# A change to a kernel

A Trainium2 kernel in Tile for eight cores. Each change is traced through the code before it is run; then its result is given, and at the end why.

## The inputs

From the reference program:

~~~python
D_MODEL = 1024
BATCH = 1
SEQ = 512
DEPTH = 1
HEAD_DIM = 64
GDN_HEADS = 6
GDN_CONV = 4
GDN_CHUNK = 64
GDN_WIDTH = GDN_HEADS * HEAD_DIM
NSA_HEADS = 6
NSA_KV_HEADS = 2
NSA_GROUP = NSA_HEADS // NSA_KV_HEADS
NSA_WIDTH = NSA_HEADS * HEAD_DIM
NSA_KV_WIDTH = NSA_KV_HEADS * HEAD_DIM
CMP_LEN = 32
CMP_STRIDE = 16
CMP_HIDDEN = 256
SEL_BLOCK = 64
SEL_TOPK = 16
WINDOW = 512
Q_BLOCK = 128
FORCED_SCORE = 1e4
POOL_WINDOWS = (2, 4, 8, 16)
POOL_GROUP_DIM = 64
POOL_WIDTH = 4 * POOL_GROUP_DIM
D_MIX = GDN_WIDTH + NSA_WIDTH + POOL_WIDTH
IN_SPLITS = (3 * GDN_WIDTH, GDN_WIDTH, GDN_HEADS, GDN_HEADS, NSA_WIDTH, 6 * NSA_KV_WIDTH, 3 * NSA_HEADS, POOL_WIDTH)
D_IN = 3 * GDN_WIDTH + GDN_WIDTH + GDN_HEADS + GDN_HEADS + NSA_WIDTH + 6 * NSA_KV_WIDTH + 3 * NSA_HEADS + POOL_WIDTH
D_FF = 4 * D_MODEL
EPS = 1e-6
kernel_name = "hymba_gdn_nsa_pool_hybrid"
~~~

The reference program's inputs, by name, type and shape, before any split over the cores:

~~~text
x: bfloat16 [1, 512, 1024]
norm_mix: bfloat16 [1, 1024]
w_in: bfloat16 [1, 1024, 2974]
conv_w: bfloat16 [1, 4, 1152]
a_log: bfloat16 [1, 6]
dt_bias: bfloat16 [1, 6]
gdn_norm: bfloat16 [1, 64]
nsa_q_norm: bfloat16 [1, 64]
nsa_k_norm: bfloat16 [1, 3, 64]
cmp_pos: bfloat16 [1, 2, 32, 64]
cmp_w1: bfloat16 [1, 2, 2048, 256]
cmp_w2: bfloat16 [1, 2, 256, 64]
pool_w: bfloat16 [1, 4, 64, 64]
pool_scale: bfloat16 [1, 256]
w_out: bfloat16 [1, 1024, 1024]
norm_ffn: bfloat16 [1, 1024]
w_ffn1: bfloat16 [1, 1024, 4096]
w_ffn2: bfloat16 [1, 4096, 1024]
~~~

## The kernel

This version passes the check below. Parts that the changes do not touch are left out, as marked.

~~~python
import numpy as np
import ml_dtypes
from concourse import mybir
import concourse.bass as bass
AX = ("core_a", "core_b", "hbm")
RG = [list(range(8))]
BF = mybir.dt.bfloat16
F16 = mybir.dt.float16
F32 = mybir.dt.float32
AF = mybir.ActivationFunctionType
OP = mybir.AluOpType
AL = mybir.AxisListType
NEG = -1.0e30
NTAB = 576 + 264
NCT = 128 + 384 + 64 + 64 + 128 + 64 + 64 + 64 + 128 + 128
def input_shard_spec():
    return {"w_ffn1": (None, None, AX), "w_ffn2": (None, AX, None)}
def _tables():
    p = np.arange(128)
    b = ml_dtypes.bfloat16
    i64 = np.arange(64)
    s, c = i64[:, None], i64[None, :]
# ... lines 23 to 28 left out
    def put(m):
        nonlocal o
        ct[0:m.shape[0], o:o + m.shape[1]] = m
        o += m.shape[1]
# ... lines 33 to 35 left out
        for hf in range(2):
# ... lines 37 to 53 left out
        pc = np.zeros((128, 132), np.float32)
# ... lines 55 to 71 left out
def kernel(tc, ins, outs):
    nc = tc.nc
    V, S, G, T = nc.vector, nc.scalar, nc.gpsimd, nc.tensor
# ... lines 75 to 82 left out
    with contextlib.ExitStack() as st:
# ... lines 84 to 88 left out
        pd = st.enter_context(tc.psum_pool(name="pd", bufs=1))
        def PA(shape, dt=F32, nm="a"):
            return pa.tile(shape, dt, name=nm, tag="a")
        def PB(shape, dt=F32, nm="b"):
            return pb.tile(shape, dt, name=nm, tag="b")
        def PC(shape, dt=F32, nm="c"):
            return pc_.tile(shape, dt, name=nm, tag="c")
        def PD(shape, dt=F32, nm="d"):
            return pd.tile(shape, dt, name=nm, tag="d")
        def act(o, i, f, **k):
            return S.activation(out=o, in_=i, func=f, **k)
        E = mybir.EngineType
        st.enter_context(tc.block(schedule_with_timeline_sim=True))
        st.enter_context(tc.manual_schedule(engines={E.SP}))
        scr = sb.tile([128, 256], BF, name="scr")
        V.memset(scr[:], 0.0)
        def warm(rhs, n):
            wz = PD([128, 512], F32, "wz")
            for i in range(n):
                T.matmul(wz[:, 0:rhs.shape[-1]], lhsT=scr[:, 0:128], rhs=rhs, start=True, stop=True)
        S.preload_act_table_set("natural_log_exp_and_others")
        xin = sb.tile([128, 4, 1024], BF, name="xin", tag="TG1")
        xr = ins["x"].rearrange("o (t p) d -> p (o t) d", p=128)
        cb = sb.tile([128, 128], BF, name="cb")
        nrow = sb.tile([8, 128], BF, name="nrow")
        crow = sb.tile([36, 128], BF, name="crow")
# ... lines 115 to 120 left out
        ident = cb[:, 0:128]
        win = ins["w_in"]
        wt = sb.tile([128, 3, 8, 128], BF, name="wt", tag="TG7")
# ... lines 124 to 141 left out
        vrow = sb.tile([32, 128], BF, name="vrow")
# ... lines 143 to 149 left out
        ab = sb.tile([64, 2, 6], BF, name="ab")
        sp.dma_start(out=ab[:, 0, :], in_=ins["a_log"][0:1, :].to_broadcast([64, 6]))
        sp.dma_start(out=ab[:, 1, :], in_=ins["dt_bias"][0:1, :].to_broadcast([64, 6]))
        ct = sb.tile([128, NCT], BF, name="ct")
        sp.dma_start(out=ct[:], in_=ct_d[:, :])
        tab = sb.tile([128, NTAB], BF, name="tab")
        sp.dma_start(out=tab[:], in_=tab_d[bass.ds(pid, 1)].rearrange("o p c -> (o p) c"))
        mk = tab[:, 0:576]
        pc = tab[:, 576:840].bitcast(F32)
# ... lines 159 to 167 left out
        bones = ct[:, 1088:1216]
        prow = sb.tile([64, 128], BF, name="prow")
        sp.dma_start(out=prow[:].rearrange("p (a d) -> p a d", a=2),
                     in_=ins["cmp_pos"].rearrange("o k i d -> (o k i) d").unsqueeze(1).to_broadcast([64, 2, 64]))
        w2t = sb.tile([128, 2, 2, 64], BF, name="w2t")
        xo = sb.tile([64, 1024], BF, name="xo")
        xoT = sb.tile([128, 8, 64], BF, name="xoT")
        pw = sb.tile([128, 2, 128], BF, name="pw")
        G.memset(pw[:], 0.0)
        def load_wo(i):
            sp.dma_start(out=wo[:, 2 * i:2 * i + 2], in_=ins["w_out"][0, 256 * i:256 * i + 256].rearrange("(k p) d -> p k d", p=128))
        def load_small():
            sp.dma_start(out=w2t[:].rearrange("p c k d -> p (c k) d"), in_=ins["cmp_w2"][0].rearrange("c (k p) d -> p (c k) d", p=128))
            sp.dma_start(out=xo[:], in_=ins["x"][0, bass.ds(pid * 64, 64), :])
            for hf in range(2):
                sp.dma_start(out=pw[64 * hf:64 * hf + 64, :, 64 * hf:64 * hf + 64],
                             in_=ins["pool_w"][0, hf:4:2].rearrange("g c d -> c g d"))
        w1t = sb.tile([128, 2, 16, 256], BF, name="w1t", tag="TG4")
        wo = sb.tile([128, 8, 1024], BF, name="wo", tag="TG5")
        def load_w1(c, j):
            sp.dma_start(out=w1t[64 * j:64 * j + 64, c],
                         in_=ins["cmp_w1"][0, c, 1024 * j:1024 * j + 1024].rearrange("(i d) h -> d i h", d=64))
        load_w1(0, 0)
        eps = sb.tile([128, 1], F32, name="eps")
        V.memset(eps[:], 1e-6)
        sAs = [sb.tile([128, 8, 67], BF, name=f"sA{t}") for t in range(2)]
        for t in range(2):
            V.memset(sAs[t][:, 0, 0:3], 0.0)
        kcn = sb.tile([128, 32], BF, name="kcn")
        V.memset(kcn[:], 0.0)
        pv = V.partition_id()
        def rstd_small(o, ss, n, p=128):
            t_ = wk.tile([128, 16], F32, name="rs_t")
            w_ = o.shape[-1]
            act(t_[0:p, 0:w_], ss, AF.Ln, scale=1.0 / n, bias=eps[0:p, :])
            act(o, t_[0:p, 0:w_], AF.Exp, scale=-0.5)
        def sigm(o, i, p, shape, nm, e=None):
            act(o, i, AF.Exp, scale=-1.0)
            (e or V).tensor_scalar(out=o, in0=o, scalar1=1e18, scalar2=None, op0=OP.min)
            act(o, o, AF.Ln, bias=1.0)
            act(o, o, AF.Exp, scale=-1.0)
        front = tc.manual_schedule(engines={E.PE, E.Activation, E.DVE, E.Pool})
        front.__enter__()
        ss = sb.tile([128, 4], F32, name="ss")
        rs = sb.tile([128, 4], F32, name="rs")
        hT = sb.tile([128, 8, 512], BF, name="hT", tag="TG2")
        ncol = sb.tile([128, 8], BF, name="ncol")
        ncf = sb.tile([128, 8], F32, name="ncf")
        vcol = sb.tile([128, 32], F32, name="vcol")
        hps = {}
        def sq_act(t):
            jk = wk.tile([128, 1024], BF, name="jk")
            act(jk[:], xin[:, t, :], AF.Square, accum_out=ss[:, t:t + 1])
        def sq_dve(t):
            jk = wk.tile([128, 1024], BF, name="jk")
            V.scalar_tensor_tensor(out=jk[:], in0=xin[:, t, :], scalar=1.0, in1=xin[:, t, :],
                                   op0=OP.mult, op1=OP.mult, accum_out=ss[:, t:t + 1])
        def tr_(t):
            hps[t] = PA([128, 8, 128], BF, "hps")
            for k in range(8):
                T.transpose(hps[t][:, k, :], xin[:, t, 128 * k:128 * k + 128], ident)
        def hcp(t, e, k0=0, k1=8):
            e(out=hT[:, k0:k1, 128 * t:128 * t + 128], in_=hps[t][:, k0:k1, :])
        def wscale(e, t, k0, k1):
            e.tensor_tensor(out=wt[:, t, k0:k1, :], in0=wt[:, t, k0:k1, :],
                            in1=ncol[:, k0:k1].unsqueeze(2).to_broadcast([128, k1 - k0, 128]), op=OP.mult)
        def inproj(ps, t, ks=range(8), c0=0, c1=512, first=0, last=7):
            pv_ = ps[:].rearrange("p a b -> p (a b)") if len(ps.shape) == 3 else ps[:]
            for k in ks:
                T.matmul(pv_[:, c0:c1], lhsT=wt[:, t, k, :], rhs=hT[:, k, c0:c1], start=(k == first), stop=(k == last))
        dg = sb.tile([128, 9, 4, 128], BF, name="dg", tag="TG3")
        def diag(e, i0, i1):
            if e is S:
                for i in range(i0, i1):
                    for k in range(4):
                        act(dg[:, i, k, :], ident, AF.Copy, scale=ccol[:, 9 * k + i:9 * k + i + 1])
            else:
                n = i1 - i0
                e.tensor_tensor(out=dg[:, i0:i1], in0=ident.unsqueeze(1).unsqueeze(1).to_broadcast([128, n, 4, 128]),
                                in1=ccb[:].rearrange("p (k i) -> p i k", k=4)[:, i0:i1, :].unsqueeze(3).to_broadcast([128, n, 4, 128]),
                                op=OP.mult)
        def sacopy(t, ip):
            V.tensor_tensor(out=sAs[t][:, :, 3:67], in0=ip[:], in1=rsb[:].rearrange("p (a b) -> p a b", b=64), op=OP.mult)
            V.tensor_copy(out=sAs[t][:, 1:8, 0:3], in_=sAs[t][:, 0:7, 64:67])
        ccol = sb.tile([128, 36], F32, name="ccol")
        ccb = sb.tile([128, 36], BF, name="ccb")
        rhl = sb.tile([128, 2, 4], BF, name="rhl")
        rsb = sb.tile([128, 512], F32, name="rsb")
# ... lines 256 to 262 left out
        V.tensor_copy(out=ncol[:], in_=nps[:])
        cps = PB([128, 36], BF, "ccps")
        T.transpose(cps[:], crow[:], ident[0:36, 0:36])
        V.tensor_copy(out=ccb[:], in_=cps[:])
        hcp(1, V.tensor_copy)
        V.tensor_copy(out=ccol[:], in_=ccb[:])
        V.tensor_copy(out=ncf[:], in_=ncol[:])
# ... lines 270 to 278 left out
        psg = PC([128, 512], F32, "ipg")
        def rs_bcast(t0, t1):
            rstd_small(rs[:, t0:t1], ss[:, t0:t1], 1024)
            V.tensor_copy(out=rhl[:, 0, t0:t1], in_=rs[:, t0:t1])
            V.tensor_tensor(out=rhl[:, 1, t0:t1], in0=rs[:, t0:t1], in1=rhl[:, 0, t0:t1], op=OP.subtract)
        def rs_mm(t0, t1):
            for t in range(t0, t1):
                for i in range(2):
                    T.matmul(rbp[:, 128 * t:128 * t + 128], lhsT=rhl[:, i, t:t + 1].to_broadcast([128, 128]), rhs=ident,
                             start=(i == 0), stop=(i == 1))
            S.copy(out=rsb[:, 128 * t0:128 * t1], in_=rbp[:, 128 * t0:128 * t1])
# ... lines 290 to 305 left out
        A = [sb.tile([128, 8, 67], BF, name=f"A{t}") for t in range(2)]
        with tc.collective(replica_groups=RG, shared_outs=[a[:] for a in A], sems=2) as cc:
            i0 = cc.remote_dma_broadcast_einops(A[0][:], sAs[0][:], remote_sem=cc.sems[0], rearrange="R p S f -> S p R f")
            inproj(ip1, 1)
            T.transpose(vps[:], vrow[:], ident[0:32, 0:32])
            diag(G, 6, 7)
            diag(V, 5, 6)
            for k in range(8):
                act(wt[:, 2, k, :], wt[:, 2, k, :], AF.Copy, scale=ncf[:, k:k + 1])
            sacopy(1, ip1)
            i1 = cc.remote_dma_broadcast_einops(A[1][:], sAs[1][:], remote_sem=cc.sems[1], rearrange="R p S f -> S p R f")
            V.tensor_copy(out=vcol[:], in_=vps[:])
            diag(G, 7, 8)
            diag(G, 8, 9)
            inproj(psg, 2, range(4))
            cc.wait_inc(cc.sems[0], i0, acquire=[A[0][:]])
            cc.wait_inc(cc.sems[1], i1, acquire=[A[1][:]])
        kvs = sb.tile([128, 512], F32, name="kvs")
        al = sb.tile([64, 6], F32, name="al")
        act(al[:], ab[:, 0, :], AF.Exp)
        gqk = sb.tile([128, 3], F32, name="gqk")
        V.tensor_scalar(out=gqk[:], in0=vcol[:, 20:23], scalar1=vcol[:, 19:20], scalar2=0.125, op0=OP.mult, op1=OP.mult)
        front.__exit__(None, None, None)
        gpid = G.partition_id()
        gt = sb.tile([1, 4], BF, name="gt")
        sp.dma_start(out=gt[:, 0:1], in_=A[0][0:1, 0, 0:1])
        load_w1(0, 1), load_w1(1, 0), load_w1(1, 1)
        load_small(), load_wo(0)
        ksq = sb.tile([128, 512], BF, name="ksq")
        S8 = sb.tile([128, 8, 3, 64], BF, name="S8", tag="TG7")
        V.memset(S8[:, 0], 0.0)
        def bch(ap):
            return ap.unsqueeze(2).to_broadcast([ap.shape[0], ap.shape[1], 64])
        def bcm(ap, n=3):
            return ap.unsqueeze(1).to_broadcast([ap.shape[0], n, 64])
        def half(hf):
            return slice(64 * hf, 64 * hf + 64)
        qkv = sb.tile([128, 9, 64], BF, name="qkv")
        def conv(lo, hi, pool):
            cp = pool([128, hi - lo, 64], F32, "cp")
            for i in range(lo, hi):
                a_ = A[0][:, i] if i < 6 else A[0][:, 7] if i == 6 else A[1][:, i - 7]
                for k in range(4):
                    T.matmul(cp[:, i - lo, :], lhsT=dg[:, i, k, :], rhs=a_[:, k:k + 64], start=(k == 0), stop=(k == 3))
            return cp
        sgs = {}
        def silu_(i, cp, step):
            if step == 0:
                sgs[i] = sb.tile([128, 3, 64], F32, name=f"sg{i}")
            sg = sgs[i]
            if step == 0:
                act(sg[:], cp[:], AF.Exp, scale=-1.0)
                V.tensor_scalar(out=sg[:], in0=sg[:], scalar1=1e18, scalar2=None, op0=OP.min)
            elif step == 1:
                act(sg[:], sg[:], AF.Ln, bias=1.0)
                act(sg[:], sg[:], AF.Exp, scale=-1.0)
            else:
                V.tensor_tensor(out=qkv[:, 3 * i:3 * i + 3, :], in0=cp[:], in1=sg[:], op=OP.mult)
        kh = sb.tile([128, 3, 64], F16, name="kh")
        qh = sb.tile([128, 3, 64], F16, name="qh")
        nps_ = {}
        def l2n_(i, o, pool, step):
            x_ = qkv[:, 3 * i:3 * i + 3, :]
            if step == 0:
                sq_ = sb.tile([128, 3, 64], BF, name=f"sq{i}")
                V.tensor_tensor(out=sq_[:], in0=x_, in1=x_, op=OP.mult)
                nps_[i] = pool([128, 3, 64], F32, "np")
                T.matmul(nps_[i][:], lhsT=bones, rhs=sq_[:], start=True, stop=True)
            elif step == 1:
                nr_ = sb.tile([128, 3, 64], F32, name=f"nr{i}")
                act(nr_[:], nps_[i][:], AF.Ln, bias=eps[:])
                act(nr_[:], nr_[:], AF.Exp, scale=-0.5)
                nps_[i] = nr_
            else:
                V.tensor_tensor(out=o[:], in0=x_, in1=nps_[i][:], op=OP.mult)
        def rowsum(gp, mask, beta):
            if mask is not None:
                T.matmul(gp[:], lhsT=i2, rhs=bcm(mask), start=True, stop=False)
            for h in range(6):
                o = gp[half(h % 2), h // 2, :]
                T.matmul(o, lhsT=hl[:, 0, h:h + 1].to_broadcast([128, 64]), rhs=tri, start=(mask is None), stop=(mask is None) or (not beta and h >= 4))
                if beta:
                    T.matmul(o, lhsT=hl[:, 1, h:h + 1].to_broadcast([128, 64]), rhs=ist, start=False, stop=(h >= 4))
        def blockdiag(e, j, nm, src):
            o = sb.tile([128, 3, 2, 64], F16, name=nm)
            e.tensor_tensor(out=o[:], in0=src.unsqueeze(2).to_broadcast([128, 3, 2, 64]),
                            in1=mbd[:, j].unsqueeze(1).to_broadcast([128, 3, 2, 64]), op=OP.mult)
            return o[:].rearrange("p q a b -> p q (a b)")
        sm_ = {}
        rhs = sb.tile([128, 3, 128], F16, name="rhs")
        kd = sb.tile([128, 3, 64], F16, name="kd")
        kvt = {}
        def htr(o, i, idn):
            for j in range(3):
                for hf in range(2):
                    T.transpose(o[half(hf), j, :], i[half(hf), j, :], idn[half(hf), half(hf)])
        def kv_ev(i):
            o = (rhs[:, :, 0:64], rhs[:, :, 64:128], kd[:])[i]
            V.tensor_tensor(out=o, in0=kvt[0 if i != 0 else 1][:], in1=bch(sm_[("beta", "begx", "kds")[i]]), op=OP.mult)
        nqf = A[1][:, 5:8, 3:67]
        nsq = sb.tile([128, 3, 64], BF, name="nsq")
        qn = sb.tile([128, 3, 4, 64], BF, name="qn")
        nr = sb.tile([128, 3, 64], F32, name="nr")
        zf = A[1][:, 2:5, 3:67]
        zs = sb.tile([128, 3, 64], BF, name="zs")
        zt = sb.tile([128, 3, 64], F32, name="zt")
        zr = sb.tile([128, 3, 64], F32, name="zr")
        def z_(step):
            if step == 0:
                act(zr[:], zf, AF.Exp, scale=-1.0)
                V.tensor_scalar(out=zr[:], in0=zr[:], scalar1=1e18, scalar2=None, op0=OP.min)
            elif step == 1:
                act(zr[:], zr[:], AF.Ln, bias=1.0)
                act(zr[:], zr[:], AF.Exp, scale=-1.0)
                V.scalar_tensor_tensor(out=zs[:], in0=zf, scalar=vcol[:, 18:19], in1=zr[:], op0=OP.mult, op1=OP.mult)
            else:
                ztp = PA([128, 3, 64], BF, "ztp")
                htr(ztp, zs, ident)
                S.copy(out=zt[:], in_=ztp[:])
        gate = sb.tile([64, 6, 3], F32, name="gate")
        gg = sb.tile([128, 2, 5], F32, name="gg")
        def gates():
            ge = sb.tile([64, 18], F32, name="ge")
            act(ge[:], bg[:, 64:82], AF.Exp, scale=-1.0)
            V.tensor_scalar(out=ge[:], in0=ge[:], scalar1=1.0, scalar2=1e30, op0=OP.add, op1=OP.min)
            V.reciprocal(out=gate[:].rearrange("p a b -> p (a b)"), in_=ge[:])
            for hf in range(2):
                G.tensor_copy(out=gg[half(hf), :, 0:2], in_=gate[:, hf:6:3, 1:3])
                G.tensor_copy(out=gg[half(hf), :, 2], in_=gate[:, 2:6:3, 1 + hf])
                G.tensor_copy(out=gg[half(hf), :, 3], in_=gate[:, hf:6:3, 0])
                G.tensor_copy(out=gg[half(hf), :, 4], in_=gate[:, 2:6:3, 0])
        def q_scale(br):
            if br == 1:
                G.tensor_tensor(out=nr[:], in0=nr[:], in1=nqf, op=OP.mult)
            G.tensor_scalar(out=qn[:, br, 0:3], in0=nr[:], scalar1=gqk[:, br:br + 1], scalar2=1.0, op0=OP.mult, op1=OP.mult)
            if br == 0:
                G.tensor_copy(out=qn[:, 0, 3, :], in_=qn[:, 0, 2, :])
        VA = sb.tile([128, 2, 4, 2, 64], BF, name="VA")
        def v_tr(br):
            vp = PB([128, 4, 128], BF, "vp")
            for kt in range(4):
                T.transpose(vp[:, kt, :], B8[:, 3 + 2 * br, 128 * kt:128 * kt + 128], ident)
            (V.tensor_copy if br else S.copy)(out=VA[:, br], in_=vp[:].rearrange("p k (g d) -> p k g d", d=64))
        qkT = sb.tile([128, 3, 64], F16, name="qkT")
        GT = sb.tile([128, 3, 64], F16, name="GT")
        qd0 = sb.tile([128, 3, 64], F32, name="qd0")
        egr = sb.tile([128, 3, 64], F32, name="egr")
        def qk_a():
            gp0 = PA([128, 3, 64], F32, "gp0")
            rowsum(gp0, cm[:, 0, :], False)
            egp = PA([128, 3, 64], F32, "egp")
            rowsum(egp, None, False)
            df0 = wk.tile([128, 3, 64], F32, name="df")
            V.tensor_tensor(out=df0[:], in0=gp0[:], in1=bch(gs[:, 0, :]), op=OP.subtract)
            act(egr[:], egp[:], AF.Exp)
            act(DT[:, 0], df0[:], AF.Exp)
        def qk_b():
            kp = PA([128, 3, 64], F32, "kpq")
            for q in range(3):
                for hf in range(2):
                    T.matmul(kp[half(hf), q, :], lhsT=kh[half(hf), q, :], rhs=qh[half(hf), q, :], start=True, stop=True)
            V.scalar_tensor_tensor(out=qkT[:], in0=kp[:], scalar=0.125, in1=DT[:, 0], op0=OP.mult, op1=OP.mult)
            V.scalar_tensor_tensor(out=qd0[:], in0=qh[:], scalar=0.125, in1=egr[:], op0=OP.mult, op1=OP.mult)
        def qk_c():
            gp_ = PA([128, 3, 64], F32, "gtp")
            for q in range(3):
                for hf in range(2):
                    T.matmul(gp_[half(hf), q, :], lhsT=w[half(hf), q, :], rhs=qkT[half(hf), q, :], start=True, stop=True)
            V.tensor_tensor(out=GT[:], in0=qd0[:], in1=gp_[:], op=OP.subtract)
        yT = sb.tile([128, 8, 64], BF, name="yT")
        def pool_0():
            uw = sb.tile([128, 2, 80], F32, name="uw", tag="TG14")
            B8f = B8[:].rearrange("p r f -> p (r f)")
            for t in range(2):
                V.tensor_copy(out=uw[:, t, :], in_=B8f[:, bass.ds(pv * 64 + (6 + t) * 512 - 16, 80)])
            V.tensor_scalar(out=uw[:, :, 0:16], in0=uw[:, :, 0:16], scalar1=pc[:, 129:130], scalar2=None, op0=OP.mult)
            sws.append(uw)
        sws = []
        def pool_1(i0, i1):
            for i, sh in list(enumerate((1, 2, 4, 8)))[i0:i1]:
                prev = sws[-1]
                n_ = sb.tile([128, 2, 80], F32, name=f"sw{i}")
                lo = 2 * sh - 1
                G.tensor_tensor(out=n_[:, :, lo:80], in0=prev[:, :, lo:80], in1=prev[:, :, lo - sh:80 - sh], op=OP.add)
                sws.append(n_)
        def pool_2():
            uw, sw = sws[0], sws[1:]
            mn = sb.tile([128, 2, 64], F32, name="mn")
            for gi in range(4):
                P_ = slice(64 * (gi % 2), 64 * (gi % 2) + 64)
                G.tensor_tensor(out=mn[P_, gi // 2, :], in0=sw[gi][P_, gi // 2, 16:80],
                                in1=pc[P_, 64 * (gi // 2):64 * (gi // 2) + 64], op=OP.mult)
            mu = sb.tile([128, 2, 64], BF, name="mu")
            G.tensor_tensor(out=mu[:], in0=mn[:], in1=uw[:, :, 16:80], op=OP.subtract)
            sm_["mu"] = mu
        def pool_b():
            mu = sm_["mu"]
            pop = PA([128, 2, 64], F32, "pop")
            for t in range(2):
                T.matmul(pop[:, t, :], lhsT=pw[:, t, :], rhs=mu[:, t, :], start=True, stop=True)
            for t in range(2):
                V.tensor_scalar(out=yT[:, 6 + t, :], in0=pop[:, t, :], scalar1=vcol[:, 16 + t:17 + t], scalar2=None, op0=OP.mult)
        kc2 = sb.tile([128, 2, 2, 512], BF, name="kc2", tag="TG6")
        hp = []
        hb = sb.tile([128, 2, 2], F32, name="hb")
        hx = sb.tile([128, 2, 2, 62], F32, name="hx")
        hr = sb.tile([128, 2, 2, 62], F32, name="hr")
        hid = sb.tile([128, 2, 2, 62], BF, name="hid")
        Vm = sb.tile([128, 4, 64], BF, name="Vm")
        G.memset(Vm[:], 0.0)
        pcs = sb.tile([128, 2, 2, 32], F32, name="pcs")
        pce = sb.tile([128, 4, 32], BF, name="pce")
        pcm = sb.tile([128, 4, 32], BF, name="pcm")
        pcT = sb.tile([128, 128], BF, name="pcT")
        def c_pos():
            pp = PD([128, 64], BF, "pp")
            T.transpose(pp[:], prow[:], ident[0:64, 0:64])
            for j in range(2):
                for g in range(2):
                    V.tensor_copy(out=kc2[64 * j:64 * j + 64, :, g, 496:512],
                                  in_=pp[64 * j:64 * j + 64, :].rearrange("p (c j i) -> p c j i", c=2, j=2)[:, :, j, :])
        def c_kc():
            for g in range(2):
                for j in range(2):
                    G.tensor_copy(out=kc2[64 * j:64 * j + 64, :, g, 0:496], in_=B8[64 * g:64 * g + 64, 0:2, 16 * j:16 * j + 496])
        def c_hp(c, hh_):
            if not hp:
                hpt = PD([128, 2, 2, 64], F32, "hp")
                hp.extend(hpt[:, i] for i in range(2))
            for i0 in range(16):
                T.matmul(hp[c][:, hh_, :], lhsT=w1t[:, c, i0, 128 * hh_:128 * hh_ + 128],
                         rhs=kc2[:, c, :, :].rearrange("p g (b i) -> p g b i", i=16)[:, :, :, i0],
                         start=(i0 == 0), stop=(i0 == 15))
        def c_silu(c, step):
            hpv = hp[c]
            if step == 0:
                V.tensor_copy(out=hb[:, c], in_=hpv[:, :, 63])
                V.tensor_tensor(out=hx[:, c].rearrange("p c (g b) -> p c g b", g=2), in0=hpv.rearrange("p b (g t) -> p b g t", g=2)[:, :, :, 0:31],
                                in1=hb[:, c].unsqueeze(2).unsqueeze(3).to_broadcast([128, 2, 2, 31]), op=OP.add)
            elif step == 1:
                act(hr[:, c], hx[:, c], AF.Exp, scale=-1.0)
                V.tensor_scalar(out=hr[:, c], in0=hr[:, c], scalar1=1e18, scalar2=None, op0=OP.min)
            elif step == 2:
                act(hr[:, c], hr[:, c], AF.Ln, bias=1.0)
                act(hr[:, c], hr[:, c], AF.Exp, scale=-1.0)
            else:
                V.tensor_tensor(out=hid[:, c], in0=hx[:, c], in1=hr[:, c], op=OP.mult)
        ckt = {}
        def c_k(step):
            if step == 0:
# ... lines 556 to 560 left out
                ckt["q"] = sb.tile([128, 31], BF, name="ksq2")
                act(ckt["q"][:], kcp[:], AF.Square)
            elif step == 1:
                kssp = PA([128, 31], F32, "kssp")
                T.matmul(kssp[:], lhsT=bones, rhs=ckt["q"][:], start=True, stop=True)
                kcl = ckt["l"] = sb.tile([128, 31], F32, name="kcl")
# ... lines 567 to 570 left out
        def c_v():
            vcp = PA([128, 64], F32, "vcp")
            for b_ in range(4):
                g = b_ // 2
                for hh_ in range(2):
                    T.matmul(vcp[32 * b_:32 * b_ + 31, :], lhsT=hid[:, 1, hh_, 31 * g:31 * g + 31], rhs=w2t[:, 1, hh_, :],
                             start=(hh_ == 0), stop=(hh_ == 1))
            for b_ in range(4):
                V.tensor_copy(out=Vm[32 * b_:32 * b_ + 31, b_, :], in_=vcp[32 * b_:32 * b_ + 31, :])
        def c_score():
            for g in range(2):
                gs = slice(64 * g, 64 * g + 64)
                scp = PC([128, 2, 32], F32, "scp")
                T.matmul(scp[:], lhsT=ident, rhs=mk[:, 512:544].unsqueeze(1).to_broadcast([128, 2, 32]), start=True, stop=False)
                T.matmul(scp[:, 0, :], lhsT=qn[gs, 0, 0:2, :], rhs=kcn[gs, :], start=False, stop=False)
                T.matmul(scp[:, 1, :], lhsT=qn[gs, 0, 2:4, :], rhs=kcn[gs, :], start=False, stop=True)
                mx = wk.tile([128, 2], F32, name="mx")
                V.tensor_reduce(out=mx[:], in_=scp[:], axis=AL.X, op=OP.max)
                V.tensor_tensor(out=pcs[:, g], in0=scp[:], in1=mx[:].unsqueeze(2).to_broadcast([128, 2, 32]), op=OP.subtract)
        def c_prob():
            act(pce[:], pcs[:].rearrange("p a b c -> p (a b) c"), AF.Exp)
            V.tensor_tensor(out=pcm[:], in0=pce[:], in1=mk[:, 544:576].unsqueeze(1).to_broadcast([128, 4, 32]), op=OP.mult)
            cs = sb.tile([128, 4], F32, name="cs")
            V.tensor_reduce(out=cs[:], in_=pcm[:], axis=AL.X, op=OP.add)
            V.tensor_scalar(out=cs[:], in0=cs[:], scalar1=1e-30, scalar2=None, op0=OP.max)
            V.reciprocal(out=cs[:], in_=cs[:])
            V.tensor_tensor(out=cs[:].rearrange("p (g j) -> p g j", g=2), in0=cs[:].rearrange("p (g j) -> p g j", g=2), in1=gg[:, :, 3:5], op=OP.mult)
            V.tensor_tensor(out=pcm[:], in0=pcm[:], in1=cs[:].unsqueeze(2).to_broadcast([128, 4, 32]), op=OP.mult)
        yns = []
        def yn():
            if not yns:
                yns.append(PD([128, 3, 64], F32, "yn"))
                T.matmul(yns[0][:], lhsT=scr[:, 0:128], rhs=scr[:, 0:192], start=True, stop=False)
            return yns[0]
        def c_av():
            pctp = PC([128, 128], BF, "pctp")
            T.transpose(pctp[:], pcm[:].rearrange("p a b -> p (a b)"), ident)
            S.copy(out=pcT[:], in_=pctp[:])
            for h in range(6):
                g, t = h // 3, h % 3
                T.matmul(yn()[half(h % 2), h // 2, :], lhsT=Vm[:, 2 * g + t // 2, :], rhs=pcT[:, half(t % 2)], start=False, stop=(h >= 4))
        mkA = mk[:, 0:512]
        PTs, ut = {}, {}
        sct = [(g, ti) for g in range(2) for ti in range(3)]
        def sc_mm(i):
            g, ti = sct[i]
            gs_ = half(g)
            ut[i] = sp_ = PC([128, 512], F32, "sc")
            if ti < 2:
                T.matmul(sp_[:], lhsT=qn[gs_, 1 + ti, 0:2, :], rhs=B8[gs_, 2 + 2 * ti, :], start=True, stop=False)
            else:
                for br in range(2):
                    T.matmul(sp_[half(br), :], lhsT=qn[gs_, 1 + br, 2, :], rhs=B8[gs_, 2 + 2 * br, :], start=True, stop=False)
            T.matmul(sp_[:], lhsT=ident, rhs=mkA, start=False, stop=True)
        def sc_max(i):
            nm = sb.tile([128, 2], F32, name=f"nm{i}")
            V.tensor_reduce(out=nm[:, 0:1], in_=ut[i][:], axis=AL.X, op=OP.max, negate=True)
            ut[i] = ut[i], nm
        def sc_exp(i):
            sp_, nm = ut[i]
            pe = wk.tile([128, 512], BF, name="pe", tag="pe", bufs=3)
            act(pe[:], sp_[:], AF.Exp, bias=nm[:, 0:1], accum_out=nm[:, 1:2])
            ut[i] = pe, nm
        def sc_scale(i):
            g, ti = sct[i]
            pe, nm = ut[i]
            V.reciprocal(out=nm[:, 1:2], in_=nm[:, 1:2])
            V.tensor_scalar(out=pe[:], in0=pe[:], scalar1=nm[:, 1:2], scalar2=gg[:, g, ti:ti + 1], op0=OP.mult, op1=OP.mult)
        def sc_tr(i, e):
            pe, nm = ut[i]
            ptp = PB([128, 4, 128], BF, "ptp")
            for kt in range(4):
                T.transpose(ptp[:, kt, :], pe[:, 128 * kt:128 * kt + 128], ident)
            PT = sb.tile([128, 4, 128], BF, name=f"PT{i}")
            e(out=PT[:], in_=ptp[:])
            PTs[sct[i]] = PT
        def attend(i):
            g, ti = sct[i]
            for j in range(2):
                t, br = (j, ti) if ti < 2 else (2, j)
                h = 3 * g + t
                for kt in range(4):
                    T.matmul(yn()[half(h % 2), h // 2, :], lhsT=VA[:, br, kt, g, :], rhs=PTs[g, ti][:, kt, half(j)],
                             start=False, stop=False)
        man = tc.manual_schedule(engines={E.PE, E.Activation, E.DVE, E.Pool})
        man.__enter__()
        hpc = tc.high_priority()
        hpc.__enter__()
        bgp = PB([64, 128], BF, "bgp")
        T.transpose(bgp[:], A[0][:, 6, 3:67], ident)
        ck = conv(3, 6, PA)
        G.tensor_tensor(out=nsq[:], in0=nqf, in1=nqf, op=OP.mult)
        inproj(psg, 2, range(4, 8))
        bg = sb.tile([64, 128], F32, name="bg")
        V.tensor_copy(out=bg[:], in_=bgp[:])
        t2 = sb.tile([64, 2, 6], F32, name="t2")
        V.tensor_scalar(out=t2[:, 0, :], in0=bg[:, 0:6], scalar1=-1.0, scalar2=None, op0=OP.mult)
        V.tensor_tensor(out=t2[:, 1, :], in0=bg[:, 6:12], in1=ab[:, 1, :], op=OP.add)
        t2n = sb.tile([64, 2, 6], F32, name="t2n")
        V.scalar_tensor_tensor(out=t2n[:], in0=t2[:], scalar=-1.0, in1=t2[:], op0=OP.mult, op1=OP.min)
        silu_(1, ck, 0)
        t2e = sb.tile([64, 2, 6], F32, name="t2e")
        act(t2e[:], t2n[:], AF.Exp)
        t2l = sb.tile([64, 2, 6], F32, name="t2l")
        act(t2l[:], t2e[:], AF.Ln, bias=1.0)
        silu_(1, ck, 1)
        gates()
        V.tensor_tensor(out=kvs[:], in0=psg[:], in1=rsb[:], op=OP.mult)
        spl = sb.tile([64, 2, 6], F32, name="spl")
        V.scalar_tensor_tensor(out=spl[:], in0=t2[:], scalar=0.0, in1=t2l[:], op0=OP.max, op1=OP.add)
        gb = sb.tile([64, 2, 6], F32, name="gb")
        V.scalar_tensor_tensor(out=gb[:, 0, :], in0=spl[:, 1, :], scalar=-1.0, in1=al[:], op0=OP.mult, op1=OP.mult)
        V.tensor_scalar(out=gb[:, 1, :], in0=spl[:, 0, :], scalar1=-1.0, scalar2=None, op0=OP.mult)
        hl = sb.tile([128, 2, 6], BF, name="hl")
        V.tensor_copy(out=hl[0:64], in_=gb[:])
        silu_(1, ck, 2)
        V.tensor_tensor(out=hl[64:128], in0=gb[:], in1=hl[0:64], op=OP.subtract)
        act(ksq[:], kvs[:], AF.Square)
        diag(G, 0, 1), diag(G, 1, 2), diag(G, 2, 3)
        warm(scr[:], 3)
        l2n_(1, kh, PA, 0)
        gsp = PB([128, 3, 3], F32, "gsp")
        for hf in range(2):
            for j, (l, k) in enumerate(((tri, 0), (on16, 0), (ist, 1))):
                T.matmul(gsp[half(hf), j, :], lhsT=l, rhs=hl[:, k, hf:6:2], start=True, stop=True)
        gp1 = PB([128, 3, 64], F32, "gp1")
        rowsum(gp1, cm[:, 1, :], True)
        l2n_(1, kh, PA, 1)
        pss = PC([128, 512], F32, "kss")
        T.matmul(pss[:], lhsT=bones, rhs=ksq[:], start=True, stop=True)
        c_pos()
        gs = sb.tile([128, 3, 3], F32, name="gs")
        V.tensor_copy(out=gs[:], in_=gsp[:])
        df = wk.tile([128, 3, 64], F32, name="df")
        V.tensor_tensor(out=df[:], in0=gp1[:], in1=bch(gs[:, 0, :]), op=OP.subtract)
        l2n_(1, kh, PA, 2)
        DT = sb.tile([128, 2, 3, 64], F32, name="DT", tag="TG8")
        act(DT[:, 1], df[:], AF.Exp)
        kp = PA([128, 3, 64], F32, "kp")
        for q in range(3):
            for hf in range(2):
                T.matmul(kp[half(hf), q, :], lhsT=kh[half(hf), q, :], rhs=kh[half(hf), q, :], start=True, stop=True)
        DTb = sb.tile([128, 3, 2, 64], F32, name="DTb", tag="TG9")
        V.tensor_tensor(out=DTb[:], in0=DT[:, 1].unsqueeze(2).to_broadcast([128, 3, 2, 64]),
                        in1=mbd[:, 0].unsqueeze(1).to_broadcast([128, 3, 2, 64]), op=OP.mult)
        kl = sb.tile([128, 512], F32, name="kl", tag="TG13")
        kr = sb.tile([128, 512], F32, name="kr", tag="TG14")
        sB = sb.tile([128, 512], BF, name="sB")
        act(kl[:], pss[:], AF.Ln, scale=1.0 / 64, bias=eps[:])
        act(kr[:], kl[:], AF.Exp, scale=pc[:, 128:129])
        def full(nm):
            return sb.tile([128, 3, 128], F16, name=nm)
        Ub = full("Ub")
        V.tensor_tensor(out=Ub[:].rearrange("p q (a b) -> p q a b", a=2), in0=kp[:].unsqueeze(2).to_broadcast([128, 3, 2, 64]),
                        in1=DTb[:], op=OP.mult)
        U = sb.tile([128, 3, 64], F16, name="U")
        V.tensor_tensor(out=U[:], in0=kp[:], in1=DT[:, 1], op=OP.mult)
        Um = blockdiag(G, 1, "Um", U[:])
        tp = PA([128, 3, 128], F16, "tp")
        for q in range(3):
            T.transpose(tp[:, q, :], Ub[:, q, :], id16)
        kvt[0] = PB([128, 3, 64], F16, "ktp")
        htr(kvt[0], kh, id16)
        Lb = full("Lb")
        S.copy(out=Lb[:], in_=tp[:])
        idb = id16.unsqueeze(1).to_broadcast([128, 3, 128])
        us = sb.tile([128, 3, 64], F16, name="Us")
        V.tensor_tensor(out=us[:], in0=U[:], in1=bcm(m16), op=OP.mult)
        Y = sb.tile([128, 3, 64], F16, name="Y0")
        V.tensor_tensor(out=Y[:], in0=bcm(is16), in1=us[:], op=OP.subtract)
        dec = sb.tile([128, 4, 3], F32, name="dec")
        V.tensor_tensor(out=dec[:, 0], in0=gs[:, 1], in1=gs[:, 0], op=OP.subtract)
        V.tensor_tensor(out=dec[:, 1], in0=gs[:, 0], in1=gs[:, 2], op=OP.add)
        V.tensor_copy(out=dec[:, 2:4], in_=gs[:, 1:3])
        act(dec[:], dec[:], AF.Exp)
        for j, nm in enumerate(("kds", "begx", "gl", "beta")):
            sm_[nm] = dec[:, j]
        X = full("X0")
        V.tensor_tensor(out=X[:], in0=idb, in1=Lb[:], op=OP.subtract)
        V.tensor_tensor(out=sB[:], in0=kvs[:], in1=kr[:], op=OP.mult)
        def square(lev):
            nonlocal lc, uc
            pl = PA([128, 3, 128], F32, "pl")
            for q in range(3):
                T.matmul(pl[:, q, :], lhsT=uc[:, q, :], rhs=lc[:, q, :], start=True, stop=True)
            pu = PA([128, 3, 128], F32, "pu")
            for q in range(3):
                T.matmul(pu[:, q, :], lhsT=lc[:, q, :], rhs=uc[:, q, :], start=True, stop=True)
            lc, uc = full(f"l2_{lev}"), full(f"u2_{lev}")
            pw_.append((lc, uc))
            S.copy(out=lc[:], in_=pl[:])
            V.tensor_copy(out=uc[:], in_=pu[:])
        yxp, pw_ = {}, []
        def yx_mm(lev):
            lc, uc = pw_[lev]
            yxp["x"] = px = PB([128, 3, 128], F32, "px")
            T.matmul(px[:], lhsT=id16, rhs=X[:], start=True, stop=False)
            for q in range(3):
                T.matmul(px[:, q, :], lhsT=uc[:, q, :], rhs=X[:, q, :], start=False, stop=(q == 2))
            yxp["y"] = py = PB([128, 3, 64], F32, "py")
            T.matmul(py[:], lhsT=id16, rhs=Y[:], start=True, stop=False)
            for q in range(3):
                T.matmul(py[:, q, :], lhsT=lc[:, q, :], rhs=Y[:, q, :], start=False, stop=(q == 2))
        def yx_ev(lev):
            nonlocal X, Y
            X, Y = full(f"X{lev}"), sb.tile([128, 3, 64], F16, name=f"Y{lev}")
            S.copy(out=X[:], in_=yxp["x"][:])
            V.tensor_copy(out=Y[:], in_=yxp["y"][:])
        B8 = sb.tile([128, 8, 512], BF, name="B8", tag="TG17")
        with tc.collective(replica_groups=RG, shared_outs=[B8[:]], sems=1) as cc:
            inc = cc.remote_dma_broadcast_einops(B8[:], sB[:], remote_sem=cc.sems[0], repeat="R p f -> S p R f")
            nsp = PC([128, 3, 64], F32, "nsp")
            T.matmul(nsp[:], lhsT=bones, rhs=nsq[:], start=True, stop=True)
            lc, uc = Lb, Ub
            square(0)
            cv = conv(6, 9, PD)
            kv_ev(1)
            act(nr[:], nsp[:], AF.Ln, scale=1.0 / 64, bias=eps[:])
            act(nr[:], nr[:], AF.Exp, scale=-0.5)
            q_scale(1), q_scale(2), q_scale(0)
            glI = sb.tile([128, 3, 64], F32, name="glI", tag="TG12")
            G.tensor_tensor(out=glI[:], in0=bcm(is16), in1=bch(sm_["gl"]), op=OP.mult)
            G.tensor_copy(out=xoT[:], in_=hT[:, :, bass.ds(gpid * 64, 64)])
            cc.wait_inc(cc.sems[0], inc, acquire=[B8[:]])
        square(1)
        yx_mm(0)
# ... lines 797 to 799 left out
        yx_mm(1)
        silu_(2, cv, 0)
        yx_ev(2)
        c_kc()
        yx_mm(2)
        yx_ev(3)
        silu_(2, cv, 1)
        Yb = blockdiag(V, 2, "Yb", Y[:])
        pn = PA([128, 3, 128], F32, "pn")
# ... lines 809 to 813 left out
        Nn, Mn = full("Nn"), full("Mn")
        S.copy(out=Nn[:], in_=pn[:])
        V.tensor_copy(out=Mn[:], in_=pm[:])
        silu_(2, cv, 2)
# ... lines 818 to 825 left out
        Z = full("Z")
        V.tensor_tensor(out=Z[:], in0=Yb, in1=pz[:], op=OP.subtract)
        N2 = full("N2")
        S.copy(out=N2[:], in_=p2[:])
        kv_ev(0)
        YF = full("YF")
        pf = [PA([128, 2 - i, 128], F32, "pf") for i in range(2)]
        T.matmul(pf[0][:], lhsT=id16, rhs=Z[:, 0:2], start=True, stop=False)
        T.matmul(pf[1][:], lhsT=id16, rhs=Z[:, 2:3], start=True, stop=False)
        for q in range(3):
            T.matmul(pf[q // 2][:, q % 2, :], lhsT=N2[:, q, :], rhs=Z[:, q, :], start=False, stop=(q > 0))
        S.copy(out=YF[:, 0:2], in_=pf[0][:])
        V.tensor_copy(out=YF[:, 2:3], in_=pf[1][:])
        u = sb.tile([128, 3, 64], BF, name="u")
        w = sb.tile([128, 3, 64], F16, name="w")
        sE = sb.tile([128, 2, 3, 64], BF, name="sE")
# ... lines 842 to 847 left out
        V.tensor_copy(out=w[:], in_=wp[:])
        S.copy(out=u[:], in_=up[:])
        mp = [PA([128, 3, 64], F32, "mp") for j in range(2)]
        for j in range(2):
            for q in range(3):
                for hf in range(2):
                    l, r = (w, kd) if j == 0 else (kd, u)
                    T.matmul(mp[j][half(hf), q, :], lhsT=l[half(hf), q, :], rhs=r[half(hf), q, :], start=True, stop=True)
        V.tensor_tensor(out=sE[:, 0].bitcast(F16), in0=glI[:], in1=mp[0][:], op=OP.subtract)
        S.copy(out=sE[:, 1], in_=mp[1][:])
        hpc.__exit__(None, None, None)
        man.__exit__(None, None, None)
        f1 = sb.tile([128, 8, 512], BF, name="f1", tag="TG1")
        f2 = sb.tile([128, 4, 1024], BF, name="f2", tag="TG2")
        def load_f1(i):
            sp.dma_start(out=f1[:, 4 * i:4 * i + 4], in_=ins["w_ffn1"][0, 512 * i:512 * i + 512].rearrange("(k p) d -> p k d", p=128))
        sp.dma_start(out=gt[:, 1:2], in_=B8[0:1, 0, 0:1])
        load_wo(1), load_wo(2), load_wo(3)
        E8 = sb.tile([128, 8, 2, 3, 64], BF, name="E8", tag="TG16")
        with tc.collective(replica_groups=RG, shared_outs=[E8[:]], sems=1) as cc:
            inc = cc.remote_dma_broadcast_einops(E8[:], sE[:], remote_sem=cc.sems[0], repeat="R p a h f -> S p R a h f")
            V2, S2 = V.tensor_copy, S.copy
            sc_mm(0)
            sc_max(0)
            v_tr(0)
            v_tr(1)
            sc_exp(0)
            sc_mm(1)
            sc_max(1)
            c_hp(0, 0)
# ... lines 878 to 890 left out
            sc_mm(3)
            silu_(0, cq, 0)
            sc_tr(1, V2)
            c_hp(1, 0), c_hp(1, 1)
            c_silu(0, 1)
            sc_max(3)
            silu_(0, cq, 1)
            c_silu(0, 2)
            pool_b()
            cc.wait_inc(cc.sems[0], inc, acquire=[E8[:]])
        sp.dma_start(out=gt[:, 2:3], in_=E8[0:1, 0, 0, 0, 0:1])
        load_f1(0), load_f1(1)
        for i in range(2):
            sp.dma_start(out=f2[:, 2 * i:2 * i + 2], in_=ins["w_ffn2"][0, 256 * i:256 * i + 256].rearrange("(k p) d -> p k d", p=128))
        def scan(j, e):
            sp2 = PA([128, 3, 64], F32, "sp2")
            T.matmul(sp2[:], lhsT=ident, rhs=E8[:, j, 1], start=True, stop=(j == 0))
            if j > 0:
                for h in range(6):
                    T.matmul(sp2[half(h % 2), h // 2, :], lhsT=E8[half(h % 2), j, 0, h // 2, :].bitcast(F16),
                             rhs=S8[half(h % 2), j, h // 2, :], start=False, stop=(h >= 4))
            e(out=S8[:, j + 1], in_=sp2[:])
        with tc.high_priority():
            scan(0, S2)
        silu_(0, cq, 2)
        l2n_(0, qh, PA, 0)
        sc_scale(2)
        sc_exp(3)
        c_silu(0, 3)
        c_silu(1, 0)
        with tc.high_priority():
            scan(1, S2)
        l2n_(0, qh, PA, 1)
        sc_tr(2, V2)
        c_k(0)
# ... lines 926 to 957 left out
        Sc = sb.tile([128, 3, 64], BF, name="Sc")
        S8f = S8[:].rearrange("p r h f -> p (r h f)")
        V.tensor_copy(out=Sc[:].rearrange("p h f -> p (h f)"), in_=S8f[:, bass.ds(pv * 192, 192)])
# ... lines 961 to 966 left out
        osq = sb.tile([128, 3, 64], F32, name="osq", tag="TG10")
        act(osq[:], op_[:], AF.Square)
        on = sb.tile([128, 3, 64], F32, name="on", tag="TG11")
        V.tensor_tensor(out=on[:], in0=op_[:], in1=zt[:], op=OP.mult)
        sc_tr(4, S2)
        sc_scale(5)
        oss = sb.tile([128, 3], F32, name="oss")
        V.tensor_reduce(out=oss[:], in_=osq[:], axis=AL.X, op=OP.add)
        ors = sb.tile([128, 3], F32, name="ors")
# ... lines 976 to 979 left out
        yg = sb.tile([128, 3, 64], BF, name="yg")
        V.tensor_tensor(out=yg[:], in0=on[:], in1=bch(ors[:]), op=OP.mult)
        yp_ = PB([128, 3, 64], BF, "ytp")
        htr(yp_, yg, ident)
        S.copy(out=yT[:, 0:3, :], in_=yp_[:])
        attend(4), attend(5)
        c_av()
        S.copy(out=yT[:, 3:6, :], in_=yn()[:])
# ... lines 988 to 996 left out
        H8 = [sb.tile([128, 8, 4, 64], BF, name=f"H8{n}", tag=("TG3", "TG8")[n]) for n in range(2)]
        sH = [sb.tile([128, 4, 64], BF, name=f"sH{n}") for n in range(2)]
# ... lines 999 to 1005 left out
        x2 = sb.tile([64, 1024], F32, name="x2")
# ... lines 1007 to 1010 left out
        s2 = sb.tile([64, 2], F32, name="s2")
        for n in range(2):
            ns = slice(512 * n, 512 * n + 512)
            V.tensor_tensor(out=x2[:, ns], in0=wps[n][:], in1=xo[:, ns], op=OP.add)
            jk2 = wk.tile([64, 512], F32, name="jk2", tag="jk")
            act(jk2[:], x2[:, ns], AF.Square, accum_out=s2[:, n:n + 1])
        s2t = sb.tile([64, 1], F32, name="s2t")
        V.tensor_tensor(out=s2t[:], in0=s2[:, 0:1], in1=s2[:, 1:2], op=OP.add)
        r2l = sb.tile([64, 1], F32, name="r2l")
        act(r2l[:], s2t[:], AF.Ln, scale=1.0 / 1024, bias=eps[0:64, :])
        r2 = sb.tile([64, 1], F32, name="r2")
        act(r2[:], r2l[:], AF.Exp, scale=-1.0)
        aT = sb.tile([128, 4, 512], BF, name="aT", tag="TG6")
# ... lines 1024 to 1029 left out
        for m in range(4):
            fp = fps[m]
            rl = wk.tile([128, 512], BF, name="rl")
# ... lines 1033 to 1035 left out
        parts = [sb.tile([64, 8, cw], BF, name=f"part{n}", tag=("TG4", "TG7", "TG3")[n]) for n, (c0, cw) in enumerate(pieces)]
        recv = [sb.tile([64, 8, cw], BF, name=f"recv{n}", tag=("TG16", "TG17", "TG1")[n]) for n, (c0, cw) in enumerate(pieces)]
        O8 = sb.tile([64, 8, 1024], BF, name="O8", tag="TG5")
        with tc.collective(replica_groups=RG, shared_outs=[r[:] for r in recv] + [O8[:]], sems=6) as cc:
# ... lines 1040 to 1049 left out
            for n, (c0, cw) in enumerate(pieces):
# ... lines 1051 to 1055 left out
                fin = sb.tile([64, cw], BF, name=f"fin{n}")
# ... lines 1057 to 1064 left out
~~~

## The check

Each version is built for the chip and then run in the instruction-level simulator with its race detector on. The run must end, and the outputs must be finite and agree with the reference within bounds. A version can fail by a data race, a semaphore race, a deadlock, NaN or inf, wrong values, a read of memory that it has not written, or a refusal by the build. The simulator fills memory that was never written with NaN and refuses most reads of bytes that still belong to an earlier tile. Tile gives a tile its slot at its first write; tiles of one tag take their slots in the order in which the code first writes them, while other ready work may be reordered; a deadlock over slots is found when the kernel is built.

## Change 1, to the kernel above

~~~diff
--- before.py
+++ after.py
@@ -333,7 +333,6 @@
         load_small(), load_wo(0)
         ksq = sb.tile([128, 512], BF, name="ksq")
         S8 = sb.tile([128, 8, 3, 64], BF, name="S8", tag="TG7")
-        V.memset(S8[:, 0], 0.0)
         def bch(ap):
             return ap.unsqueeze(2).to_broadcast([ap.shape[0], ap.shape[1], 64])
         def bcm(ap, n=3):
@@ -518,7 +517,7 @@
         pcm = sb.tile([128, 4, 32], BF, name="pcm")
         pcT = sb.tile([128, 128], BF, name="pcT")
         def c_pos():
-            pp = PD([128, 64], BF, "pp")
+            pp = PC([128, 64], BF, "pp")
             T.transpose(pp[:], prow[:], ident[0:64, 0:64])
             for j in range(2):
                 for g in range(2):
@@ -616,12 +615,13 @@
             g, ti = sct[i]
             gs_ = half(g)
             ut[i] = sp_ = PC([128, 512], F32, "sc")
-            if ti < 2:
-                T.matmul(sp_[:], lhsT=qn[gs_, 1 + ti, 0:2, :], rhs=B8[gs_, 2 + 2 * ti, :], start=True, stop=False)
-            else:
-                for br in range(2):
-                    T.matmul(sp_[half(br), :], lhsT=qn[gs_, 1 + br, 2, :], rhs=B8[gs_, 2 + 2 * br, :], start=True, stop=False)
-            T.matmul(sp_[:], lhsT=ident, rhs=mkA, start=False, stop=True)
+            for c in (slice(0, 256), slice(256, 512)):
+                if ti < 2:
+                    T.matmul(sp_[:, c], lhsT=qn[gs_, 1 + ti, 0:2, :], rhs=B8[gs_, 2 + 2 * ti, c], start=True, stop=False)
+                else:
+                    for br in range(2):
+                        T.matmul(sp_[half(br), c], lhsT=qn[gs_, 1 + br, 2, :], rhs=B8[gs_, 2 + 2 * br, c], start=True, stop=False)
+                T.matmul(sp_[:, c], lhsT=ident, rhs=mkA[:, c], start=False, stop=True)
         def sc_max(i):
             nm = sb.tile([128, 2], F32, name=f"nm{i}")
             V.tensor_reduce(out=nm[:, 0:1], in_=ut[i][:], axis=AL.X, op=OP.max, negate=True)
@@ -674,8 +674,6 @@
         t2l = sb.tile([64, 2, 6], F32, name="t2l")
         act(t2l[:], t2e[:], AF.Ln, bias=1.0)
         silu_(1, ck, 1)
-        gates()
-        V.tensor_tensor(out=kvs[:], in0=psg[:], in1=rsb[:], op=OP.mult)
         spl = sb.tile([64, 2, 6], F32, name="spl")
         V.scalar_tensor_tensor(out=spl[:], in0=t2[:], scalar=0.0, in1=t2l[:], op0=OP.max, op1=OP.add)
         gb = sb.tile([64, 2, 6], F32, name="gb")
@@ -683,33 +681,31 @@
         V.tensor_scalar(out=gb[:, 1, :], in0=spl[:, 0, :], scalar1=-1.0, scalar2=None, op0=OP.mult)
         hl = sb.tile([128, 2, 6], BF, name="hl")
         V.tensor_copy(out=hl[0:64], in_=gb[:])
-        silu_(1, ck, 2)
         V.tensor_tensor(out=hl[64:128], in0=gb[:], in1=hl[0:64], op=OP.subtract)
-        act(ksq[:], kvs[:], AF.Square)
-        diag(G, 0, 1), diag(G, 1, 2), diag(G, 2, 3)
-        warm(scr[:], 3)
-        l2n_(1, kh, PA, 0)
         gsp = PB([128, 3, 3], F32, "gsp")
         for hf in range(2):
             for j, (l, k) in enumerate(((tri, 0), (on16, 0), (ist, 1))):
                 T.matmul(gsp[half(hf), j, :], lhsT=l, rhs=hl[:, k, hf:6:2], start=True, stop=True)
         gp1 = PB([128, 3, 64], F32, "gp1")
         rowsum(gp1, cm[:, 1, :], True)
+        silu_(1, ck, 2)
+        l2n_(1, kh, PA, 0)
+        V.tensor_tensor(out=kvs[:], in0=psg[:], in1=rsb[:], op=OP.mult)
         l2n_(1, kh, PA, 1)
-        pss = PC([128, 512], F32, "kss")
-        T.matmul(pss[:], lhsT=bones, rhs=ksq[:], start=True, stop=True)
-        c_pos()
         gs = sb.tile([128, 3, 3], F32, name="gs")
         V.tensor_copy(out=gs[:], in_=gsp[:])
         df = wk.tile([128, 3, 64], F32, name="df")
         V.tensor_tensor(out=df[:], in0=gp1[:], in1=bch(gs[:, 0, :]), op=OP.subtract)
-        l2n_(1, kh, PA, 2)
         DT = sb.tile([128, 2, 3, 64], F32, name="DT", tag="TG8")
         act(DT[:, 1], df[:], AF.Exp)
+        l2n_(1, kh, PA, 2)
         kp = PA([128, 3, 64], F32, "kp")
         for q in range(3):
             for hf in range(2):
                 T.matmul(kp[half(hf), q, :], lhsT=kh[half(hf), q, :], rhs=kh[half(hf), q, :], start=True, stop=True)
+        act(ksq[:], kvs[:], AF.Square)
+        pss = PC([128, 512], F32, "kss")
+        T.matmul(pss[:], lhsT=bones, rhs=ksq[:], start=True, stop=True)
         DTb = sb.tile([128, 3, 2, 64], F32, name="DTb", tag="TG9")
         V.tensor_tensor(out=DTb[:], in0=DT[:, 1].unsqueeze(2).to_broadcast([128, 3, 2, 64]),
                         in1=mbd[:, 0].unsqueeze(1).to_broadcast([128, 3, 2, 64]), op=OP.mult)
@@ -717,7 +713,6 @@
         kr = sb.tile([128, 512], F32, name="kr", tag="TG14")
         sB = sb.tile([128, 512], BF, name="sB")
         act(kl[:], pss[:], AF.Ln, scale=1.0 / 64, bias=eps[:])
-        act(kr[:], kl[:], AF.Exp, scale=pc[:, 128:129])
         def full(nm):
             return sb.tile([128, 3, 128], F16, name=nm)
         Ub = full("Ub")
@@ -733,6 +728,7 @@
         htr(kvt[0], kh, id16)
         Lb = full("Lb")
         S.copy(out=Lb[:], in_=tp[:])
+        act(kr[:], kl[:], AF.Exp, scale=pc[:, 128:129])
         idb = id16.unsqueeze(1).to_broadcast([128, 3, 128])
         us = sb.tile([128, 3, 64], F16, name="Us")
         V.tensor_tensor(out=us[:], in0=U[:], in1=bcm(m16), op=OP.mult)
@@ -787,7 +783,11 @@
             kv_ev(1)
             act(nr[:], nsp[:], AF.Ln, scale=1.0 / 64, bias=eps[:])
             act(nr[:], nr[:], AF.Exp, scale=-0.5)
+            gates()
+            diag(G, 0, 1), diag(G, 1, 2), diag(G, 2, 3)
+            c_pos()
             q_scale(1), q_scale(2), q_scale(0)
+            G.memset(S8[:, 0], 0.0)
             glI = sb.tile([128, 3, 64], F32, name="glI", tag="TG12")
             G.tensor_tensor(out=glI[:], in0=bcm(is16), in1=bch(sm_["gl"]), op=OP.mult)
             G.tensor_copy(out=xoT[:], in_=hT[:, :, bass.ds(gpid * 64, 64)])
@@ -852,9 +852,9 @@
             for q in range(3):
                 for hf in range(2):
                     l, r = (w, kd) if j == 0 else (kd, u)
-                    T.matmul(mp[j][half(hf), q, :], lhsT=l[half(hf), q, :], rhs=r[half(hf), q, :], start=True, stop=True)
-        V.tensor_tensor(out=sE[:, 0].bitcast(F16), in0=glI[:], in1=mp[0][:], op=OP.subtract)
-        S.copy(out=sE[:, 1], in_=mp[1][:])
+                    e2 = T.matmul(mp[j][half(hf), q, :], lhsT=l[half(hf), q, :], rhs=r[half(hf), q, :], start=True, stop=True)
+        e0 = V.tensor_tensor(out=sE[:, 0].bitcast(F16), in0=glI[:], in1=mp[0][:], op=OP.subtract)
+        e1 = S.copy(out=sE[:, 1], in_=mp[1][:])
         hpc.__exit__(None, None, None)
         man.__exit__(None, None, None)
         f1 = sb.tile([128, 8, 512], BF, name="f1", tag="TG1")
@@ -871,6 +871,9 @@
             sc_max(0)
             v_tr(0)
             v_tr(1)
+            later = contextlib.ExitStack()
+            for e_ in (e0, e1, e2):
+                later.enter_context(tc.issue_after(e_.ins))
             sc_exp(0)
             sc_mm(1)
             sc_max(1)
@@ -897,6 +900,7 @@
             silu_(0, cq, 1)
             c_silu(0, 2)
             pool_b()
+            later.close()
             cc.wait_inc(cc.sems[0], inc, acquire=[E8[:]])
         sp.dma_start(out=gt[:, 2:3], in_=E8[0:1, 0, 0, 0, 0:1])
         load_f1(0), load_f1(1)
~~~

### Trace

1. The hunks, in order:
   - V's memset of `S8[:, 0]` (tag TG7) is removed.
   - `c_pos` takes `pp` from PC instead of PD.
   - `sc_mm` splits its bank into columns 0:256 and 256:512.
   - `gates()` and the `kvs` product leave their place after `silu_(1, ck, 1)`.
   - `silu_(1, ck, 2)`, l2n steps 0 and 2, `kvs`, `ksq` and `pss` move later. The three diags and `c_pos` leave that place, and `warm(scr[:], 3)` goes.
   - `kr` (TG14) moves after the `Lb` copy.
   - Inside the B8 collective, `gates()`, diag 0 to 2, `c_pos` and `G.memset(S8[:, 0], 0.0)` are added.
   - `e0`, `e1`, `e2` name the last writers of `sE` and the last `mp` matmul. The E8 collective opens `issue_after` on them and closes it before `wait_inc`.

2. Who writes S8 block 0 before it is read? `scan(j)` writes `S8[:, j + 1]` and, for j > 0, reads `S8[:, j]`, so it reads blocks 1 and up. The printed reader of block 0 is `S8f[:, bass.ds(pv * 192, 192)]`: core 0 reads elements 0:192, which is exactly 3 × 64, block 0. That read comes far after the new memset, and Tile orders the pair by their shared tile. Pool may write SBUF, so the operand is legal.

3. Does the TG7 slot still change hands correctly? `wt` holds it first. Its last printed reader is `inproj(psg, 2, range(4, 8))`, early in the `man` block. S8's first write is now the Pool memset, in code order after that and before `scan`. `part1` comes last. Pool waits for a PE instruction that depends on nothing Pool does later. Closed by that inproj line, which precedes the memset.

4. `sc_mm`: does the second `start=True` damage the first half? The Trainium skill's PSUM page says a `first_mm` matmul clears the written-bits, not the data, of the whole 2 KiB bank on the quadrants written.
   - For ti = 0, columns 0:256 are written with start, then `ident`/`mkA[:, 0:256]` adds with bits set. That half is complete.
   - Columns 256:512 then start: the bits of 0:256 are cleared, but its data stays, and no later matmul targets 0:256.
   - `mkA[:, 256:512]` accumulates on bits just set.

5. For ti = 2 the two starts write partitions 0:64 and 64:128, disjoint quadrants, so br = 1 does not clear br = 0's bits. The mask matmul then finds all 128 partitions set in that column half. The second trip repeats this at 256:512. Shapes: lhsT is 64 × 64, rhs 64 × 256, output 64 × 256; the mask is 128 × 256. All 512 columns are written before `sc_max` reads them. Had both starts come before either mask add, the first half would have lost its scores. The loop body closes each half first.

6. `pp` in PC. From `psg` on, the printed order of first writes in that tag is `psg`, `pss`, `nsp`, `pp`, then `sc`. The PC buffer count is left out, so the worst case, one slot, is taken.
   - `pss` needs `kvs` read from `psg`: V does that before `ksq`, and `ksq` precedes `pss`.
   - `nsp` needs `act(kl[:], pss[:], ...)`, earlier on ACT.
   - `pp` needs `act(nr[:], nsp[:], ...)`. ACT reaches it after the `lc` copy of `square(0)`, whose matmuls PE has already issued.
   - `sc` needs V's copies of `pp`, also earlier.
   There is no cycle, even with one slot. The tile is 128 × 64 BF, one bank; `pctp` is also BF in this tag.

7. PD has `bufs=1`: `pp` and this `warm` tile drop out, so `cv` follows whatever came earlier, then `hp`, then `yn`. Removing holders only shortens that chain. No printed line reads `wz`.

8. `c_pos` writes `kc2[..., 496:512]`, and `c_kc` writes 0:496 after the collective. `c_hp` reads both much later. `prow` was loaded by DMA long before. PE, V, PSUM and SBUF roles are as before.

9. Manual order on V, PE and ACT in the rearranged stretch.
   - PE: `gsp`, `gp1`, `np`, `kp`, `pss`.
   - V: `hl` lower, `hl` upper, `qkv` product, `sq`, `kvs`, `gs`, `df`, `kh`, `DTb`.
   - ACT: `nr1` Ln and Exp, `DT`, `ksq`, `kl`, `Lb`, `kr`.
   `np` needs `sq`, which waits only for `sg` and `ck`. `kh` needs `nr1`; ACT's `DT` needs `df`, which V reaches before `kh`. `kp` needs `kh`. `ksq` needs `kvs`, already issued. If PB had one slot, `gp1` would wait for V's `gs`, and V reaches that without a PE result later than `gsp`.

10. `kr` after `Lb`: `Lb` waits for `tp`, which waits for `Ub`, which waits for `kp` and `DTb`. None of them reads `kr`. Its printed reader `sB` is the last V line before `square`, after the new place. TG14's later holder `uw` is still written after `kr`, in `pool_0`.

11. `gates()` in the collective reads `bg`, written by `V.tensor_copy(out=bg[:], in_=bgp[:])`. ACT computes `ge` after `nr`; V adds and inverts; Pool copies to `gg`. The printed readers of `gg`, in `sc_scale` and `c_prob`, are called later. V waits for ACT and Pool for V, with nothing pointing back.

12. Diag 0 to 2 fill `dg[:, 0:3]`. `conv(3, 6)` and `conv(6, 9)` read indices 3 to 8 only. The line producing `cq` is left out, but it likely falls in the later code, since its reader `silu_(0, cq, 0)` is in the E8 collective. Pool inputs `ident` and `ccb` are SBUF.

13. Can the `issue_after` edges close a cycle? They make later V, ACT and PE instructions of the block follow `e0`, `e1` and `e2`. Those three depend on `w`, `u`, `kd`, `glI` and `mp`, all traced earlier. `sc_mm(0)`, `v_tr(0)` and `v_tr(1)` stay outside the block, and so do their PB evacuations. `sc_exp(0)`, which frees the first score bank, now waits for `e1`. Does anything leading to `e1` need PC after `sc` 0? The printed PC holders `nsp` and `pp` precede it in the tag; `mp` comes from PA. An ordering edge alone also removes no data wait.

14. `later.close()` precedes `cc.wait_inc`, and the broadcast is issued before the block opens. So the send is not queued behind the delayed work, and the semaphore and its count are unchanged. `e2` is bound on every inner trip and ends as the j = 1, q = 2, hf = 1 matmul. Whether the returned object has `.ins` is an unseen builder detail; the form matches an instruction handle.

15. Forecast: no fault appears in the printed lines. The riskiest new access is the second-half start in `sc_mm`, which clears the bank's bits. The line that closes it is the mask matmul with `stop=True` inside the column loop, which finishes each half first. Second is the late `S8[:, 0]` write, closed by the much later `Sc` copy. The remaining risk lies in the `issue_after` edges and in the left-out lines.

Verdict before the run: it passes the check (chance of passing: 86 in 100).

### Result

The version passed the check.

## Why change 1 passed

A near version deadlocked:

~~~text
concourse.bass_interp.DeadlockException: Deadlock detected!
Tile pp_584 (needed by I-585, InstMatmult from kernel.py::521) is waiting for a slot of tag 'd' of pool 'pd' (bufs=1); all of that tag's slots are held by cp_553.
If the tiles on a line above must be live at the same time, raise bufs= for their tag or give some of them another tag.
Core 0, ins I-586, InstTensorCopy from kernel.py::524 deadlocked waiting for instruction I-585, InstMatmult from kernel.py::521 to complete in instruction I-586
Core 0, ins I-587, InstTensorCopy from kernel.py::524 deadlocked waiting for instruction I-585, InstMatmult from kernel.py::521 to complete in instruction I-587
[cut]
~~~

From that version to this one:

~~~diff
--- before.py
+++ after.py
@@ -518,5 +518,5 @@
         pcT = sb.tile([128, 128], BF, name="pcT")
         def c_pos():
-            pp = PD([128, 64], BF, "pp")
+            pp = PC([128, 64], BF, "pp")
             T.transpose(pp[:], prow[:], ident[0:64, 0:64])
             for j in range(2):
~~~

The easiest place to break was the PSUM slot of `pp` after `c_pos()` moved into the B8 collective. It now stands after `cv = conv(6, 9, PD)`, and `pd` has `bufs=1`. The last reader of `cv` is the V product in `silu_(2, cv, 2)`, far below `c_pos()`. V, ACT and PE are in a manual schedule there, so V must issue `c_pos`'s copies of `pp` before that product.

With `pp = PD(...)` the transpose needs the slot that `cv` holds, the copies need the transpose, and the product that frees `cv` stands behind the copies on V. The near version's message says this: `pp_584` for I-585 waits for tag 'd', held by `cp_553`, and I-586 and I-587, two of the four copies, wait for I-585. `cp_553` is `cv`: `conv` names its tile `cp`, and `conv(6, 9, PD)` is the only call of it above `c_pos()` that takes PD. The rest is cut.

`pp = PC([128, 64], BF, "pp")` avoids it. The preceding printed tile of that tag, `nsp`, is freed by `act(nr[:], nsp[:], ...)`, which needs nothing after `c_pos`. In the kernel before the change, `c_pos()` stood above `conv(6, 9, PD)`, so `pp` was already copied out.

The deciding rule comes from the code and the message: a one-slot tag cannot serve a tile whose consumer precedes, in the manual order of one engine, the last reader of the slot's holder. The near version has no program, so nothing reaches a chip.

The trace in hindsight. The forecast was right. Step 6 decided it: it set the printed order of PC and, taking even one slot, showed `pp` waiting only for `act(nr[:], nsp[:], ...)`. Step 7 listed `cv` as a PD holder with `bufs=1` but did not say that `pp` left in PD would have blocked behind it, and step 15 ranked `sc_mm` as the riskiest place instead. Step 14 left the form `e_.ins` as an unseen builder detail, and step 13 left the `issue_after` edges partly on unseen lines; the pass settles both for the build and the simulator. Step 6 rested on the left-out buffer count of PC, which it bounded by the worst case. Step 12 left the producer of `cq` open.

To carry over. When a helper that takes a PSUM tile is moved later within a manual schedule, check which tile of its tag is live at the new place, and whether that tile's last reader stands behind the helper's own instructions on the same engine.
